# Transformer block: gated linear and forgetting attention, convolutional feed-forward, gated per-layer projection

A Trainium2 kernel in Tile, and a series of changes to it. Each change is traced through the code, then its result is given.

The kernel splits each float32 operand of its weight matmuls into a rounded `F32R` part and its remainder and forms three partial products in PSUM, using 6 `mm` banks and 2 `mx` banks. Weight units come in on the sync queue in program order, `unit` preparing up to two beyond the one that it returns, and `x_half` accumulates a 1024-column half for both 128-token blocks in four banks that `evac` drains one at a time. Generators in `mixers`, advanced by `pull`, weave attention and normalization work between the matmuls. Large activations share the 14 slots of tag `S8`, each 8 KiB per partition, and a slot returns when the last access of its tile is done. Semaphores between engines and DMAs are generated from the tile accesses, and the DRAM tiles `x1d` and `ppd` carry values across the feed-forward loop.

## The inputs

The reference program's inputs, by name, type and shape:

~~~text
x: float32 [1, 256, 2048]
p: float32 [1, 1, 256, 256]
w_in: float32 [1, 2048, 13336]
w_gla_lr: float32 [1, 16, 1024]
b_gla_lr: float32 [1, 1024]
gla_norm_g: float32 [1, 512]
b_forget: float32 [1, 8]
w_branch_gla: float32 [1, 2048, 2048]
w_branch_fox: float32 [1, 1024, 2048]
w_out: float32 [1, 2048, 2048]
ln1_g: float32 [1, 2048]
ln1_b: float32 [1, 2048]
w_gate: float32 [1, 2048, 5632]
w_up: float32 [1, 2048, 5632]
conv_w: float32 [1, 3, 5632]
conv_b: float32 [1, 5632]
w_down: float32 [1, 5632, 2048]
ln2_g: float32 [1, 2048]
ln2_b: float32 [1, 2048]
w_ple_gate: float32 [1, 2048, 2048]
w_ple_proj: float32 [1, 256, 2048]
~~~

## The kernel

This version passes the check below.

~~~python
from contextlib import ExitStack
import numpy as np
import concourse.bass as bass
import concourse.tile as tile
from concourse import mybir
from concourse._compat import with_exitstack
F32 = mybir.dt.float32
F32R = mybir.dt.float32r
BF16 = mybir.dt.bfloat16
U8 = mybir.dt.uint8
AF = mybir.ActivationFunctionType
ALU = mybir.AluOpType
AX = mybir.AxisListType
PSUM = bass.MemoryType.PSUM
DRAM = bass.MemoryType.DRAM
P = 128
D = 2048
S = 256
DFF = 5632
NF = DFF // P
H = 4
DK = 256
FH = 8
TAU = 16.0
ALPHA = 2 ** 0.25
LN_EPS = 1e-5
RMS_EPS = 1e-6
NEG = -1.0e30
NS = 1048
P_STAT = 5000
P_LN1 = (2000, 2000)
P_LN2 = (4000, 1000)
ZN_DVE = (0,)
GROWS = 96
FROWS = 104
OFF = dict(gq=0, gk=1024, gv=2048, gr=4096, glr=6144, fq=6160, fk=7184, fv=8208,
           ff=9232, ma=9240, mb=11288)
@with_exitstack
def tile_block(ctx: ExitStack, tc: tile.TileContext, wu, wfv, wpp, xT_in, x_in, pT_in, wlr,
               chan, gnorm, lng, ident_in, mask_in, cmask_in, sel_in, out):
    nc = tc.nc
    cst = ctx.enter_context(tc.tile_pool(name="cst", bufs=1))
    ring = ctx.enter_context(tc.tile_pool(name="ring", bufs=6))
    big = ctx.enter_context(tc.tile_pool(name="big", bufs=14))
    sm = ctx.enter_context(tc.tile_pool(name="sm", bufs=2))
    early = ctx.enter_context(ExitStack())
    ec = early.enter_context(tc.tile_pool(name="ec", bufs=1))
    pmm = ctx.enter_context(tc.tile_pool(name="pmm", bufs=6, space=PSUM))
    pmx = ctx.enter_context(tc.tile_pool(name="pmx", bufs=2, space=PSUM))
    dr = ctx.enter_context(tc.tile_pool(name="dr", bufs=1, space=DRAM))
    def s8(shape, dt=F32, name=None):
        return big.tile(shape, dt, tag="S8", name=name)
    def t1(name):
        return sm.tile([P, 256], F32, tag="t1", bufs=6, name=name)
    def t2(name):
        return sm.tile([P, 512], F32, tag="t2", bufs=6, name=name)
    def mmtile(name):
        return pmm.tile([P, 512], F32, tag="mm", name=name)
    def mxtile(name):
        return pmx.tile([P, 512], F32, tag="mx", name=name)
    def copy(o, i, scale=1.0):
        nc.scalar.activation(o, i, AF.Copy, bias=0.0, scale=scale)
    ctx.enter_context(tc.manual_schedule(engines={mybir.EngineType.SP}))
    nc.scalar.preload_act_table_set("natural_log_exp_and_others")
    warm = sm.tile([P, 512], BF16, tag="t1", bufs=6, name="warm")
    nc.vector.memset(warm, 0.0)
    pw_ = mmtile("warm_ps")
    for _ in range(9):
        nc.tensor.matmul(pw_, lhsT=warm[:, 0:P], rhs=warm, start=True, stop=True)
    n_prep = [0]
    ready = {}
    def prep():
        u = n_prep[0]
        n_prep[0] += 1
        his, los = [], []
        for h in range(2):
            raw = ring.tile([P, 1024], F32, tag="raw", bufs=4, name=f"raw{u}_{h}")
            nc.sync.dma_start(raw, wu[u, :, h * 1024:(h + 1) * 1024])
            hi = ring.tile([P, 1024], F32R, tag="hi", name=f"hi{u}_{h}")
            copy(hi, raw)
            lo = ring.tile([P, 1024], F32R, tag="lo", name=f"lo{u}_{h}")
            nc.vector.tensor_tensor(lo, raw, hi.bitcast(F32), ALU.subtract)
            his.append(hi)
            los.append(lo)
        ready[u] = (his, los)
    n_used = [0]
    NU = wu.shape[0]
    def unit():
        u = n_used[0]
        n_used[0] += 1
        while n_prep[0] < min(NU, u + 3):
            prep()
        return ready.pop(u)
    xT = [s8([P, 4, 512], F32R, name=f"xT{g}") for g in range(4)]
    def load_x(g, k0, k1):
        for k in range(k0, k1, 2):
            raw = t2("xraw").rearrange("p (k t) -> p k t", t=S)
            nc.sync.dma_start(raw, xT_in[:, 4 * g + k:4 * g + k + 2, :])
            copy(xT[g][:, k:k + 2, 0:256], raw)
            nc.vector.tensor_tensor(xT[g][:, k:k + 2, 256:512], raw,
                                    xT[g][:, k:k + 2, 0:256].bitcast(F32), ALU.subtract)
    chn = cst.tile([P, chan.shape[1]], F32, name="chn")
    c_blr, c_bf = 0, 8
    c_g1, c_b1, c_g2, c_b2 = 9, 25, 41, 57
    c_cw = 73
    c_cb = c_cw + 3 * NF
    ident = cst.tile([P, P], F32, name="ident")
    mask = ec.tile([P, 8, 256], U8, name="mask")
    cmask = ec.tile([P, 384], F32, name="cmask")
    sel = ec.tile([FROWS, FH], F32, name="sel")
    gnb = ec.tile([P, 512], F32, name="gnb")
    reset = ec.tile([P, 512], F32, name="reset")
    mhalf = cst.tile([P, 1], F32, name="mhalf")
    nc.gpsimd.memset(mhalf, -0.5)
    nc.gpsimd.memset(reset, 1.0)
    nc.gpsimd.memset(reset.rearrange("p (a b) -> p a b", b=128)[:, :, 0:1], 0.0)
    def load_consts():
        nc.sync.dma_start(ident, ident_in)
        nc.sync.dma_start(chn, chan)
        nc.sync.dma_start(sel, sel_in)
        nc.sync.dma_start(cmask, cmask_in)
    def load_consts2():
        nc.sync.dma_start(gnb, gnorm.broadcast_to([P, 512]))
        maskf = ring.tile([P, 8, P], F32, tag="raw", bufs=4, name="maskf")
        nc.sync.dma_start(maskf, mask_in)
        for t in range(2):
            nc.gpsimd.tensor_copy(mask[:, :, t * P:t * P + P], maskf)
    def w_unit(ps, hi, lo, act, kts, first, last, hoff=0):
        n = len(kts)
        for i, kt in enumerate(kts):
            a = act[kt // 4]
            w0 = (hoff + i) * P
            nc.tensor.matmul(ps, lhsT=hi[i // 8 if hoff == 0 else 0][:, w0 % 1024:w0 % 1024 + P],
                             rhs=a[:, kt % 4, :], start=first and i == 0, stop=False)
            nc.tensor.matmul(ps[:, 256:512],
                             lhsT=lo[i // 8 if hoff == 0 else 0][:, w0 % 1024:w0 % 1024 + P],
                             rhs=a[:, kt % 4, 0:256], start=False, stop=last and i == n - 1)
    def comb(ps, o, scale=1.0, m=P):
        tmp = t1("tmp")
        copy(tmp[:m], ps[:m, 256:512], scale)
        if scale == 1.0:
            nc.vector.tensor_tensor(o, ps[:m, 0:256], tmp[:m], ALU.add)
        else:
            nc.vector.scalar_tensor_tensor(o, ps[:m, 0:256], scale, tmp[:m],
                                           ALU.mult, ALU.add)
    def x_mm(banks, w, a, toks, first, last, cs=(0, 1)):
        hi, lo = w
        for t in toks:
            ah = a[:, t * P:t * P + P]
            al = a[:, 256 + t * P:256 + t * P + P]
            for i, (x, v) in enumerate(((ah, hi), (ah, lo), (al, hi))):
                for c in cs:
                    nc.tensor.matmul(banks[t][c], lhsT=x, rhs=v[:, c * 512:c * 512 + 512],
                                     start=first and i == 0, stop=last and i == 2)
    mixers = []
    def pull(n):
        for _ in range(n):
            while mixers:
                try:
                    next(mixers[0])
                    break
                except StopIteration:
                    mixers.pop(0)
    def x_half(name, act, K, evac, pulls=0, head=0, tail=0, mid=None, done=None):
        banks = [[mmtile(f"{name}_{t}{c}") for c in range(2)] for t in range(2)]
        n = K // 2
        def mm(i, w, toks, cs=(0, 1)):
            for j in range(2):
                kt = 2 * i + j
                x_mm(banks, (w[0][j], w[1][j]), act[kt // 4][:, kt % 4, :], toks,
                     kt == 0, kt == K - 1, cs)
        us = [unit() for _ in range(head)]
        for t in range(2):
            for i, w in enumerate(us):
                mm(i, w, (t,))
        for i in range(head, n - tail):
            mm(i, unit(), (0, 1))
            pull(pulls)
            if mid is not None and i == mid[1]:
                mid[0]()
        us = [unit() for _ in range(tail)]
        for t in range(2):
            for c in range(2):
                for i, w in enumerate(us):
                    mm(n - tail + i, w, (t,), (c,))
                evac(t, c, banks[t][c])
            if done is not None:
                done(t)
    def log_sigmoid(z, o, m, n):
        az = t2("az")
        nc.scalar.activation(az[:m, :n], z, AF.Abs, bias=0.0, scale=1.0)
        nc.scalar.activation(az[:m, :n], az[:m, :n], AF.Exp, bias=0.0, scale=-1.0)
        nc.scalar.activation(az[:m, :n], az[:m, :n], AF.Ln, bias=1.0, scale=1.0)
        nc.vector.scalar_tensor_tensor(o, z, 0.0, az[:m, :n], ALU.min, ALU.subtract)
    fv = s8([P, 2, 1024], name="fv")
    fch = ((0, 352), (352, 352), (704, 344))
    fbk = [[mmtile(f"fv_{t}{c}") for c in range(3)] for t in range(2)]
    def fv_prep(u):
        his, los = [], []
        for h in range(2):
            raw = ring.tile([P, NS], F32, tag="raw", bufs=4, name=f"fvraw{u}_{h}")
            hi = ring.tile([P, NS], F32R, tag="hi", name=f"fvhi{u}_{h}")
            lo = ring.tile([P, NS], F32R, tag="lo", name=f"fvlo{u}_{h}")
            for o, n in fch if u == 0 and h == 0 else ((0, NS),):
                e = slice(o, o + n)
                nc.sync.dma_start(raw[:, e], wfv[u, :, h, e])
                copy(hi[:, e], raw[:, e])
                nc.vector.tensor_tensor(lo[:, e], raw[:, e], hi[:, e].bitcast(F32), ALU.subtract)
            his.append(hi)
            los.append(lo)
        return his, los
    load_x(0, 0, 2)
    fvu = [fv_prep(0)]
    load_x(0, 2, 4)
    fvu.append(fv_prep(1))
    load_x(1, 0, 4)
    for u in range(8):
        hi, lo = fvu[u]
        for j in range(2):
            kt = 2 * u + j
            a = xT[kt // 4][:, kt % 4, :]
            for t in range(2):
                ah, al = a[:, t * P:t * P + P], a[:, 256 + t * P:256 + t * P + P]
                for i, (w, x) in enumerate(((hi[j], ah), (lo[j], ah), (hi[j], al))):
                    for c, (o, n) in enumerate(fch):
                        nc.tensor.matmul(fbk[t][c][:, 0:n], lhsT=x, rhs=w[:, o:o + n],
                                         start=kt == 0 and i == 0, stop=kt == 15 and i == 2)
        if u + 2 < 8:
            fvu.append(fv_prep(u + 2))
        if u == 1:
            load_x(2, 0, 4)
        elif u == 2:
            load_x(3, 0, 4)
        elif u == 4:
            load_consts()
    wraw = s8([GROWS, 1024], name="wraw")
    nc.gpsimd.memset(wraw, 0.0)
    for i in range(3):
        nc.sync.dma_start(wraw[32 * i:32 * i + 16], wlr)
    wS = s8([GROWS, 1024], F32R, name="wS")
    copy(wS, wraw)
    nc.vector.tensor_tensor(wS[64:80], wraw[64:80], wS[64:80].bitcast(F32), ALU.subtract)
    smp = mxtile("smp")
    for t in range(2):
        tk = t1("smtok")
        nc.gpsimd.memset(tk, 0.0)
        for i in range(3):
            copy(tk[:, 32 * i:32 * i + 16], fbk[t][2][:, 320:336])
        for i in range(4):
            copy(tk[:, P + 32 * i:P + 32 * i + 8], fbk[t][2][:, 336:344])
        nc.tensor.transpose(smp[:GROWS, t * P:t * P + P], tk[:, 0:GROWS], ident)
        nc.tensor.transpose(smp[:FROWS, 256 + t * P:256 + t * P + P], tk[:, P:P + FROWS], ident)
    for t in range(2):
        for c, (o, n) in enumerate(fch):
            n = min(n, 1024 - o)
            copy(fv[:, t, o:o + n], fbk[t][c][:, 0:n])
    fg = s8([P, 5, 256], F32R, name="fg")
    gS = fg[:GROWS, 0, :]
    copy(gS, smp[:GROWS, 0:256])
    nc.vector.tensor_tensor(gS[32:48], smp[32:48, 0:256], gS[32:48].bitcast(F32), ALU.subtract)
    fLb, fR = t1("fLb")[:FROWS], ec.tile([FROWS, 256], F32, name="fR")
    fL, ch = fg[:FROWS, 1, :], fg[:FROWS, 2, :]
    nc.gpsimd.memset(fLb, 0.0)
    nc.gpsimd.memset(fLb[0:8], 1.0)
    nc.gpsimd.memset(fLb[96:104], 1.0)
    nc.vector.tensor_copy(fL, fLb)
    nc.gpsimd.memset(fR, 0.0)
    nc.gpsimd.memset(fR[32:40], 1.0)
    nc.gpsimd.memset(fR[64:72], 1.0)
    zf = t2("zf")[:FROWS]
    nc.vector.tensor_scalar(zf[:, :256], smp[:FROWS, 256:512], chn[:FROWS, c_bf:c_bf + 1],
                            None, ALU.add)
    log_sigmoid(zf[:, :256], zf[:, 256:512], FROWS, 256)
    ones = t1("ones")
    nc.gpsimd.memset(ones, 1.0)
    nc.vector.tensor_tensor_scan(zf[:, :256], ones[:FROWS], zf[:, 256:512], 0.0,
                                 ALU.mult, ALU.add)
    copy(ch, zf[:, :256])
    chf = ch.bitcast(F32)
    copy(fL[32:40], zf[32:40, :256])
    nc.vector.tensor_tensor(fL[64:72], zf[64:72, :256], chf[64:72], ALU.subtract)
    nc.vector.tensor_scalar(fR[96:104], chf[96:104], -1.0, None, ALU.mult)
    nc.vector.tensor_tensor(fR[0:8], chf[0:8], zf[0:8, :256], ALU.subtract)
    gq, gk, gb = [s8([P, H, 512], name=n) for n in ("gq", "gk", "gb")]
    def gla_gates(h):
        psg = mxtile(f"psg{h}")
        for c in range(2):
            n = (2 * h + c) * P
            nc.tensor.matmul(psg[:, c * 256:c * 256 + 256], lhsT=wS[:, n:n + P],
                             rhs=gS, start=True, stop=True)
        z = t2("z")
        for c in range(2):
            nc.scalar.activation(z[:, c * 256:c * 256 + 256], psg[:, c * 256:c * 256 + 256],
                                 AF.Identity, scale=1.0,
                                 bias=chn[:, c_blr + 2 * h + c:c_blr + 2 * h + c + 1])
        g = t2("g")
        log_sigmoid(z, g, P, 512)
        nc.vector.tensor_tensor_scan(gb[:, h, :], reset, g, 0.0,
                                     ALU.mult, ALU.add)
    def gates_gen():
        for h in range(H):
            gla_gates(h)
            yield
    mixers.append(gates_gen())
    fq = s8([P, 8, 256], name="fq")
    fk = s8([P, 8, 256], name="fk")
    load_consts2()
    for nm, dst, sc in (("fq", fq, P ** -0.5), ("fk", fk, 1.0)):
        for n in range(8):
            hi, lo = unit()
            ps = mmtile(f"ps{nm}{n}")
            w_unit(ps, hi, lo, xT, range(16), True, True)
            comb(ps, dst[:, n, :], sc)
            pull(1)
    while mixers:
        pull(1)
    tc.keep_in_program_order(nc.scalar.preload_act_table_set("exp_and_others"))
    ofT = [s8([P, 4, 512], F32R, name=f"ofT{i}") for i in range(2)]
    def fox_gen():
        for h in range(FH):
            rh = fg[:FROWS, 3 + h % 2, :]
            nc.vector.tensor_scalar(rh, fR, sel[:, h:h + 1], None, ALU.mult)
            pl = mxtile(f"pl{h}")
            for t, (o, n) in enumerate(((256, 128), (0, 256))):
                nc.tensor.matmul(pl[:, o:o + 256], lhsT=fL[:, t * P:t * P + P], rhs=rh,
                                 start=True, stop=False)
                nc.tensor.matmul(pl[:, o:o + n], lhsT=fq[:, h, t * P:t * P + P],
                                 rhs=fk[:, h, 0:n], start=False, stop=True)
            lg = t2("lg")[:, 0:384]
            nc.vector.tensor_tensor(lg, pl[:, 0:384], cmask, ALU.add)
            st = sm.tile([P, 8], F32, tag="fst", name="fst")
            nc.vector.tensor_reduce(st[:, 0:1], lg[:, 256:384], AX.X, ALU.max, negate=True)
            nc.vector.tensor_reduce(st[:, 1:2], lg[:, 0:256], AX.X, ALU.max, negate=True)
            yield
            for t, (o, n) in enumerate(((256, 128), (0, 256))):
                nc.scalar.activation(lg[:, o:o + n], lg[:, o:o + n], AF.Exp,
                                     bias=st[:, t:t + 1], scale=1.0,
                                     accum_out=st[:, 2 + t:3 + t])
            nc.vector.reciprocal(st[:, 4:6], st[:, 2:4])
            for t, (o, n) in enumerate(((256, 128), (0, 256))):
                nc.vector.tensor_scalar(lg[:, o:o + n], lg[:, o:o + n], st[:, 4 + t:5 + t],
                                        None, ALU.mult)
            pt = mxtile(f"pt{h}")
            for i, d in enumerate((1, 2, 0)):
                nc.tensor.transpose(pt[:, d * P:d * P + P], lg[:, i * P:i * P + P], ident)
            pts = t2("pts")[:, 0:384]
            copy(pts, pt[:, 0:384])
            yield
            po = mxtile(f"po{h}")
            nc.tensor.matmul(po[:, 0:256], lhsT=fv[:, 0, h * P:h * P + P], rhs=pts[:, 0:256],
                             start=True, stop=False)
            nc.tensor.matmul(po[:, 128:256], lhsT=fv[:, 1, h * P:h * P + P],
                             rhs=pts[:, 256:384], start=False, stop=True)
            dst = ofT[h // 4][:, h % 4, :]
            copy(dst[:, 0:256], po[:, 0:256])
            nc.vector.tensor_tensor(dst[:, 256:512], po[:, 0:256],
                                    dst[:, 0:256].bitcast(F32), ALU.subtract)
            yield
    mixers.append(fox_gen())
    for nm, dst, sc in (("q", gq, 1.0 / 16.0), ("k", gk, 1.0)):
        for n in range(8):
            hi, lo = unit()
            ps = mmtile(f"ps{nm}{n}")
            w_unit(ps, hi, lo, xT, range(16), True, True)
            h, c = n // 2, n % 2
            comb(ps, dst[:, h, c * 256:c * 256 + 256], sc)
            pull(2)
    while mixers:
        pull(1)
    at = {}
    kq = s8([P, 4, 512], name="kq")
    nc.gpsimd.memset(kq, 0.0)
    kd, qd = [kq[:, i, :] for i in (0, 1)], [kq[:, i, :] for i in (2, 3)]
    at_all = s8([P, H, 384], name="at")
    nc.gpsimd.memset(at_all, 0.0)
    def a_gen():
        it = 0
        for h in range(H):
            q = gq[:, h, :]
            k = gk[:, h, :]
            b = gb[:, h, :]
            A = at[h] = at_all[:, h, :]
            for lev in range(9):
                if lev == 0:
                    kk, qq = k, q
                else:
                    L = 1 << lev
                    h2 = L // 2
                    kk, qq = kd[it % 2], qd[it % 2]
                    it += 1
                    v = lambda t: t.rearrange("p (n l) -> p n l", l=L)
                    e = t2("e")
                    mid = v(b)[:, :, h2 - 1:h2]
                    if lev < 8:
                        nc.vector.tensor_tensor(v(e), v(b), mid.broadcast_to([P, 512 // L, L]),
                                                ALU.subtract)
                        up = v(e)[:, :, h2:L]
                    else:
                        nc.vector.tensor_tensor(v(e)[:, :, 0:h2], v(b)[:, :, 0:h2],
                                                mid.broadcast_to([P, 2, h2]), ALU.subtract)
                        up = v(b)[:, :, h2:L]
                    nc.scalar.activation(v(e)[:, :, h2:L], up, AF.Exp, bias=0.0,
                                         scale=1.0 / TAU)
                    nc.scalar.activation(v(e)[:, :, 0:h2], v(e)[:, :, 0:h2], AF.Exp, bias=0.0,
                                         scale=-1.0 / TAU)
                    nc.vector.tensor_tensor(v(qq)[:, :, h2:L], v(q)[:, :, h2:L],
                                            v(e)[:, :, h2:L], ALU.mult)
                    nc.vector.tensor_tensor(v(kk)[:, :, 0:h2], v(k)[:, :, 0:h2],
                                            v(e)[:, :, 0:h2], ALU.mult)
                    yield
                pa = mxtile(f"pa{h}_{lev}")
                if lev < 8:
                    for t in range(2):
                        for c in range(2):
                            o = c * 256 + t * P
                            nc.tensor.matmul(pa[:, t * P:t * P + P], lhsT=kk[:, o:o + P],
                                             rhs=qq[:, o:o + P], start=c == 0, stop=c == 1)
                    nc.vector.copy_predicated(A[:, 0:256], mask[:, lev, :], pa[:, 0:256])
                else:
                    for c in range(2):
                        o = c * 256
                        nc.tensor.matmul(pa[:, 0:P], lhsT=kk[:, o:o + P],
                                         rhs=qq[:, o + P:o + 2 * P], start=c == 0, stop=c == 1)
                    copy(A[:, 256:384], pa[:, 0:P])
                yield
    mixers.append(a_gen())
    vg = [s8([P, 2, 2, 512], name=f"vg{h}") for h in range(H)]
    for nh in range(2):
        def ev_v(t, c, ps, nh=nh):
            copy(vg[2 * nh + c][:, 0, t, :], ps)
        x_half(f"gv{nh}", xT, 16, ev_v, pulls=2)
    for nh in range(2):
        def ev_r(t, c, ps, nh=nh):
            th = t2("th")
            nc.scalar.activation(th, ps, AF.Tanh, bias=0.0, scale=0.5)
            nc.vector.scalar_tensor_tensor(th, th, 1.0, ps, ALU.add, ALU.mult)
            nc.vector.scalar_tensor_tensor(vg[2 * nh + c][:, 1, t, :], th, 0.5, gnb,
                                           ALU.mult, ALU.mult)
        x_half(f"gr{nh}", xT, 16, ev_r, pulls=2)
    oT = [None] * H
    def o_gen():
        for h in range(H):
            oT[h] = s8([P, 4, 512], F32R, name=f"oT{h}")
            for t in range(2):
                po = mxtile(f"go{h}_{t}")
                if t == 0:
                    nc.tensor.matmul(po, lhsT=at[h][:, 0:128], rhs=vg[h][:, 0, 0, :],
                                     start=True, stop=True)
                else:
                    nc.tensor.matmul(po, lhsT=at[h][:, 256:384], rhs=vg[h][:, 0, 0, :],
                                     start=True, stop=False)
                    nc.tensor.matmul(po, lhsT=at[h][:, 128:256], rhs=vg[h][:, 0, 1, :],
                                     start=False, stop=True)
                sq = t2("sq")
                st = sm.tile([P, 2], F32, tag="gst", name="gst")
                nc.scalar.activation(sq, po, AF.Square, bias=0.0, scale=1.0,
                                     accum_out=st[:, 0:1])
                nc.vector.tensor_scalar(st[:, 0:1], st[:, 0:1], 1.0 / 512, RMS_EPS,
                                        ALU.mult, ALU.add)
                nc.gpsimd.tensor_tensor(st[:, 1:2], st[:, 0:1], mhalf, ALU.pow)
                og = t2("og")
                nc.vector.scalar_tensor_tensor(og, po, st[:, 1:2], vg[h][:, 1, t, :],
                                               ALU.mult, ALU.mult)
                yield
                pt = mxtile(f"gt{h}_{t}")
                for i in range(4):
                    nc.tensor.transpose(pt[:, i * P:i * P + P], og[:, i * P:i * P + P], ident)
                split_T(pt, oT[h], t)
                yield
    def split_T(pt, dst, t):
        p3 = pt.rearrange("p (k t) -> p k t", t=P)
        hi = dst[:, :, t * P:t * P + P]
        copy(hi, p3)
        nc.vector.tensor_tensor(dst[:, :, 256 + t * P:256 + t * P + P], p3,
                                hi.bitcast(F32), ALU.subtract)
    mixers.append(o_gen())
    sg = [s8([P, 8, 256], name=f"sg{i}") for i in range(4)]
    for n in range(32):
        hi, lo = unit()
        ps = mmtile(f"psm{n}")
        w_unit(ps, hi, lo, xT, range(16), True, True)
        dst = sg[n // 8][:, n % 8, :]
        comb(ps, dst)
        nc.scalar.activation(dst, dst, AF.Tanh, bias=0.0, scale=0.5)
        pull(1)
    while mixers:
        pull(1)
    early.close()
    late = ctx.enter_context(tc.tile_pool(name="late", bufs=1))
    mT = [s8([P, 4, 512], F32R, name=f"mT{i}") for i in range(4)]
    fhl = None
    for n in range(16):
        hi, lo = unit()
        psa = mmtile(f"psa{n}")
        w_unit(psa, hi, lo, oT, range(16), True, True)
        if n % 2 == 0:
            fhl = unit()
        psb = mmtile(f"psb{n}")
        j = n % 2
        w_unit(psb, fhl[0][j:j + 1], fhl[1][j:j + 1], ofT, range(8), True, True)
        ya = t1("ya")
        yb = t1("yb")
        comb(psa, ya)
        comb(psb, yb)
        nc.vector.scalar_tensor_tensor(ya, sg[n // 8][:, n % 8, :], 1.0, ya,
                                       ALU.add, ALU.mult)
        nc.vector.scalar_tensor_tensor(yb, sg[2 + n // 8][:, n % 8, :], 1.0, yb,
                                       ALU.add, ALU.mult)
        nc.vector.tensor_tensor(ya, ya, yb, ALU.add)
        dst = mT[n // 4][:, n % 4, :]
        copy(dst[:, 0:256], ya, 0.5)
        nc.vector.scalar_tensor_tensor(dst[:, 256:512], ya, 0.5, dst[:, 0:256].bitcast(F32),
                                       ALU.mult, ALU.subtract)
    x1d = dr.tile([2, P, 2048], F32, name="x1d")
    ppd = dr.tile([2, P, 2048], F32, name="ppd")
    def ln_out(zs, stats, t, act_out, cg, cb, nm, prio):
        z = zs[t]
        mv = sm.tile([P, 8], F32, tag="mv", name="mv")
        with tc.high_priority(P_STAT):
            nc.vector.bn_aggr(mv[:, 0:2], stats[t])
            nc.vector.tensor_scalar(mv[:, 2:3], mv[:, 1:2], LN_EPS, None, ALU.add)
            nc.gpsimd.tensor_tensor(mv[:, 3:4], mv[:, 2:3], mhalf, ALU.pow)
            nc.vector.tensor_scalar(mv[:, 4:5], mv[:, 0:1], -1.0, mv[:, 3:4], ALU.mult, ALU.mult)
        with tc.high_priority(prio):
            for g in range(4):
                zc = z[:, g * 512:g * 512 + 512]
                if g in ZN_DVE:
                    nc.vector.tensor_scalar(zc, zc, mv[:, 0:1], mv[:, 3:4], ALU.subtract,
                                            ALU.mult)
                else:
                    nc.scalar.activation(zc, zc, AF.Identity, scale=mv[:, 3:4], bias=mv[:, 4:5])
                pt = mxtile(f"pt{nm}{t}{g}")
                for i in range(4):
                    nc.tensor.transpose(pt[:, i * P:i * P + P], zc[:, i * P:i * P + P], ident)
                y = t2("lny").rearrange("p (k t) -> p k t", t=P)
                for i in range(4):
                    kt = 4 * g + i
                    gc, bc = chn[:, cg + kt:cg + kt + 1], chn[:, cb + kt:cb + kt + 1]
                    src = pt[:, i * P:i * P + P]
                    if i % 2:
                        nc.scalar.activation(y[:, i, :], src, AF.Identity, scale=gc, bias=bc)
                    else:
                        nc.vector.tensor_scalar(y[:, i, :], src, gc, bc, ALU.mult, ALU.add)
                hi = act_out[g][:, :, t * P:t * P + P]
                copy(hi, y)
                nc.vector.tensor_tensor(act_out[g][:, :, 256 + t * P:256 + t * P + P], y,
                                        hi.bitcast(F32), ALU.subtract)
    def residual(name, act, K, zs, stats, mid, done):
        for nh in range(2):
            def ev(t, c, ps, nh=nh):
                g = 2 * nh + c
                zc = zs[t][:, g * 512:g * 512 + 512]
                with tc.high_priority(P_STAT):
                    nc.vector.scalar_tensor_tensor(zc, zc, ALPHA, ps, ALU.mult, ALU.add)
                    nc.vector.bn_stats(stats[t][:, g, :], zc)
            x_half(f"{name}{nh}", act, K, ev, tail=2 if nh == 1 else 0, mid=(mid[nh], 4 if nh == 0 else K // 2 - 5),
                   done=done if nh == 1 else None)
    def affine(zs, gb_, after):
        for t in range(2):
            for g in range(4):
                zc = zs[t][:, g * 512:g * 512 + 512]
                nc.vector.tensor_tensor(zc, zc, gb_[0][:, g * 512:g * 512 + 512], ALU.mult)
                yield
                nc.vector.tensor_tensor(zc, zc, gb_[1][:, g * 512:g * 512 + 512], ALU.add)
                yield
            after(t)
    def load_gain(li):
        gb_ = [s8([P, 2048], name=f"lnb{li}{i}") for i in range(2)]
        for i in range(2):
            nc.sync.dma_start(gb_[i], lng[2 * li + i].broadcast_to([P, 2048]))
        return gb_
    def ple_prep(half):
        w = [s8([P, 2048], F32R, name=f"pw{half}{i}") for i in range(2)]
        pt_ = s8([P, 2, 512], F32R, name=f"pTs{half}")
        pTs = [pt_[:, k, :] for k in range(2)]
        for k in range(2):
            raw = ring.tile([P, 1024], F32, tag="raw", bufs=4, name=f"praw{half}{k}")
            nc.sync.dma_start(raw, wpp[half, :, k * 1024:k * 1024 + 1024])
            o = slice(k * 1024, k * 1024 + 1024)
            copy(w[0][:, o], raw)
            nc.vector.tensor_tensor(w[1][:, o], raw, w[0][:, o].bitcast(F32), ALU.subtract)
        pT = t2("pTr").rearrange("p (k t) -> p k t", t=S)
        nc.sync.dma_start(pT, pT_in)
        for k in range(2):
            copy(pTs[k][:, 0:256], pT[:, k, :])
            nc.vector.tensor_tensor(pTs[k][:, 256:512], pT[:, k, :],
                                    pTs[k][:, 0:256].bitcast(F32), ALU.subtract)
        return w, pTs
    def ple_proj(half, w, pTs):
        banks = [[mmtile(f"pp{half}{t}{c}") for c in range(2)] for t in range(2)]
        for k in range(2):
            o = slice(k * 1024, k * 1024 + 1024)
            x_mm(banks, (w[0][:, o], w[1][:, o]), pTs[k], (0, 1), k == 0, k == 1)
        return banks
    def ple_store(half, banks):
        for t in range(2):
            for c in range(2):
                o = t2("ppo")
                copy(o, banks[t][c])
                nc.gpsimd.dma_start(ppd[t, :, half * 1024 + c * 512:half * 1024 + c * 512 + 512], o)
    z1 = [s8([P, 2048], name=f"z1{t}") for t in range(2)]
    st1 = [sm.tile([P, 4, 6], F32, tag=f"st1{t}", bufs=1, name=f"st1{t}") for t in range(2)]
    gain = [None, None]
    def mid1():
        for t in range(2):
            nc.sync.dma_start(z1[t], x_in[t])
    x1T = [s8([P, 4, 512], F32R, name=f"x1T{g}") for g in range(4)]
    pb, pq = [], []
    def done1(t):
        if t == 1:
            for h in range(2):
                pb.append(ple_proj(h, *pq[h]))
                ple_store(h, pb[h])
        ln_out(z1, st1, t, x1T, c_g1, c_b1, "l1", P_LN1[t])
    residual("wo", mT, 16, z1, st1, (mid1, lambda: pq.extend([ple_prep(0), ple_prep(1)])), done1)
    gain[0] = load_gain(0)
    mixers.append(affine(z1, gain[0], lambda t: nc.gpsimd.dma_start(x1d[t], z1[t])))
    tc.keep_in_program_order(nc.scalar.preload_act_table_set("gelu_apprx_tanh_and_others"))
    gp = [late.tile([P, 258], F32, name=f"gp{i}") for i in range(2)]
    for i in range(2):
        nc.gpsimd.memset(gp[i][:, 0:2], 0.0)
    hT = [None] * 11
    def lt(shape, dt, name):
        return late.tile(shape, dt, name=name)
    for n in range(NF):
        if n % 4 == 0:
            hT[n // 4] = (s8 if n < 40 else lt)([P, 4, 512], F32R, name=f"hT{n // 4}")
        hi, lo = unit()
        psg = mmtile(f"psg{n}")
        w_unit(psg, hi, lo, x1T, range(16), True, True)
        g = gp[n % 2]
        comb(psg, g[:, 2:258])
        cw = [chn[:, c_cw + j * NF + n:c_cw + j * NF + n + 1] for j in range(3)]
        y = t1("yc")
        nc.vector.tensor_scalar(y, g[:, 2:258], cw[2], chn[:, c_cb + n:c_cb + n + 1],
                                ALU.mult, ALU.add)
        nc.vector.scalar_tensor_tensor(y, g[:, 1:257], cw[1], y, ALU.mult, ALU.add)
        nc.vector.scalar_tensor_tensor(y, g[:, 0:256], cw[0], y, ALU.mult, ALU.add)
        nc.scalar.activation(y, y, AF.Gelu_apprx_tanh, bias=0.0, scale=1.0)
        hi, lo = unit()
        psu = mmtile(f"psu{n}")
        w_unit(psu, hi, lo, x1T, range(16), True, True)
        u = t1("up")
        comb(psu, u)
        nc.vector.tensor_tensor(y, y, u, ALU.mult)
        dst = hT[n // 4][:, n % 4, :]
        copy(dst[:, 0:256], y)
        nc.vector.tensor_tensor(dst[:, 256:512], y, dst[:, 0:256].bitcast(F32), ALU.subtract)
        pull(1)
    z2 = [s8([P, 2048], name=f"z2{t}") for t in range(2)]
    st2 = [sm.tile([P, 4, 6], F32, tag=f"st2{t}", bufs=1, name=f"st2{t}") for t in range(2)]
    def mid2():
        for t in range(2):
            nc.sync.dma_start(z2[t], x1d[t])
        gain[1] = load_gain(1)
    x2T = [s8([P, 4, 512], F32R, name=f"x2T{g}") for g in range(4)]
    pb, pq = [], []
    def done2(t):
        ln_out(z2, st2, t, x2T, c_g2, c_b2, "l2", P_LN2[t])
    residual("dn", hT, NF, z2, st2, (mid2, lambda: None), done2)
    pp = [s8([P, 2048], name=f"ppk{t}") for t in range(2)]
    mixers.append(affine(z2, gain[1], lambda t: None))
    def mid3():
        for t in range(2):
            nc.sync.dma_start(pp[t], ppd[t])
    for nh in range(2):
        def ev_o(t, c, ps, nh=nh):
            m = 256 if nh == t == c == 1 else 512
            th = t2("tho")
            r = t2("res")
            for a in range(0, 512, m):
                e = slice(a, a + m)
                o = nh * 1024 + c * 512 + a
                nc.scalar.activation(th[:, e], ps[:, e], AF.Tanh, bias=0.0, scale=0.5)
                nc.vector.scalar_tensor_tensor(th[:, e], th[:, e], 1.0,
                                               pp[t][:, o:o + m],
                                               ALU.add, ALU.mult)
                nc.vector.scalar_tensor_tensor(r[:, e], th[:, e], 0.5, z2[t][:, o:o + m],
                                               ALU.mult, ALU.add)
                nc.sync.dma_start(out[t, :, o:o + m], r[:, e])
        x_half(f"pg{nh}", x2T, 16, ev_o, pulls=3, head=2 if nh == 0 else 0,
               tail=2 if nh == 1 else 0, mid=(mid3, 4) if nh == 0 else None)
    assert n_used[0] == NU, (n_used[0], NU)
def _wst(w):
    k, n = w.shape
    kt, nt = k // P, n // P
    per = 2048 // (kt * P)
    a = w.reshape(kt, P, nt // per, per, P).transpose(2, 1, 3, 0, 4)
    return a.reshape(nt // per, P, 2048)
def _xst(w):
    k, n = w.shape
    a = w.reshape(k // 256, 2, P, n // 1024, 1024).transpose(3, 0, 2, 1, 4)
    return a.reshape((k // 256) * (n // 1024), P, 2048)
def _chan(v):
    return v.reshape(-1, P).T
def _layout(i):
    w_in = i["w_in"][0]
    c = lambda nm, n: w_in[:, OFF[nm]:OFF[nm] + n]
    bg, bf = _wst(i["w_branch_gla"][0]), _wst(i["w_branch_fox"][0])
    br = []
    for n in range(16):
        br.append(bg[n:n + 1])
        if n % 2 == 0:
            br.append(bf[n // 2:n // 2 + 1])
    gu = np.stack([_wst(i["w_gate"][0]), _wst(i["w_up"][0])], 1).reshape(2 * NF, P, 2048)
    wu = np.concatenate(
        [_wst(c("fq", 1024)), _wst(c("fk", 1024)), _wst(c("gq", 1024)),
         _wst(c("gk", 1024)), _xst(c("gv", 2048)), _xst(c("gr", 2048)),
         _wst(c("ma", 2048)), _wst(c("mb", 2048))] + br
        + [_xst(i["w_out"][0]), gu, _xst(i["w_down"][0]),
           _xst(i["w_ple_gate"][0])], 0)
    wfv = np.concatenate([c("fv", 1024), c("glr", 16), c("ff", 8)], 1)
    wfv = wfv.reshape(8, 2, P, NS).transpose(0, 2, 1, 3)
    x = i["x"][0]
    bfo = np.zeros((P, 1), np.float32)
    for r in range(0, P, 32):
        bfo[r:r + 8, 0] = i["b_forget"][0]
    chan = np.concatenate(
        [_chan(i["b_gla_lr"][0]), bfo, _chan(i["ln1_g"][0]), _chan(i["ln1_b"][0]),
         _chan(i["ln2_g"][0]), _chan(i["ln2_b"][0])]
        + [_chan(i["conv_w"][0][j]) for j in range(3)] + [_chan(i["conv_b"][0])], 1)
    lng = np.stack([i["ln1_g"], i["ln1_b"], i["ln2_g"], i["ln2_b"]])
    s = np.arange(P)[:, None]
    t = np.arange(P)[None, :]
    masks = [s == t]
    for lev in range(1, 8):
        L = 1 << lev
        masks.append((s // L == t // L) & (s % L < L // 2) & (t % L >= L // 2))
    mask = np.stack(masks, 1).astype(np.float32)
    caus = np.where(np.arange(P)[None, :] <= np.arange(P)[:, None], 0.0, NEG).astype(np.float32)
    cmask = np.concatenate([np.zeros((P, P), np.float32), caus, caus], 1)
    sel = np.zeros((FROWS, FH), np.float32)
    for h in range(FH):
        sel[h::32, h] = 1.0
    return dict(wu=wu, wfv=wfv, wpp=_xst(i["w_ple_proj"][0]), xT=x.T.reshape(16, P, S).transpose(1, 0, 2),
                x=x.reshape(2, P, D), pT=i["p"][0, 0].T.reshape(2, P, S).transpose(1, 0, 2),
                wlr=i["w_gla_lr"][0], chan=chan, gnorm=i["gla_norm_g"], lng=lng,
                ident=np.eye(P, dtype=np.float32), mask=mask, cmask=cmask, sel=sel)
def kernel(**inputs):
    import concourse.bacc as _bacc
    from concourse.bass_utils import run_bass_kernel_spmd as _run
    host = _layout({k: np.asarray(v) for k, v in inputs.items()})
    nc = _bacc.Bacc("TRN2", target_bir_lowering=False, num_devices=1)
    arrays, args = {}, []
    for name, a in host.items():
        a = np.ascontiguousarray(a)
        arrays[f"in_{name}_dram"] = a
        args.append(nc.dram_tensor(f"in_{name}_dram", a.shape, mybir.dt.from_np(a.dtype),
                                   kind="ExternalInput").ap())
    o = nc.dram_tensor("out_0_dram", (2, P, D), F32, kind="ExternalOutput").ap()
    with tile.TileContext(nc) as tc:
        tile_block(tc, *args, o)
    r = _run(nc, [arrays], core_ids=[0])
    return r.results[0]["out_0_dram"].reshape(1, S, D)
~~~

## The check

Each version is built for the chip and then run in the instruction-level simulator with its race detector on. The run must end, and the outputs must be finite and agree with the reference within bounds. A version can fail by a data race (a PSUM bank conflict among them), a semaphore race, a deadlock, NaN or inf, wrong values, a read of memory that it has not written, or a refusal by the build. The simulator fills memory that was never written with NaN and refuses most reads of bytes that still belong to an earlier tile. Tile gives a tile its slot at its first write; tiles of one tag take their slots in the order in which the code first writes them, while other ready work may be reordered; a deadlock over slots is found when the kernel is built.

## Change 1, to the kernel above

~~~diff
--- before.py
+++ after.py
@@ -673,7 +673,7 @@
                 o = nh * 1024 + c * 512 + a
                 nc.scalar.activation(th[:, e], ps[:, e], AF.Tanh, bias=0.0, scale=0.5)
                 nc.vector.scalar_tensor_tensor(th[:, e], th[:, e], 1.0,
-                                               pp[t][:, o:o + m],
+                                               pp[nh][:, t, c * 512 + a:c * 512 + a + m],
                                                ALU.add, ALU.mult)
                 nc.vector.scalar_tensor_tensor(r[:, e], th[:, e], 0.5, z2[t][:, o:o + m],
                                                ALU.mult, ALU.add)
~~~

The operand that `ev_o` reads from `pp` is now indexed by column half, token block and column within the half, instead of by token block and full column. Two things are to be checked: whether the three-index slice fits the shape with which the `pp` tiles are declared, and whether `pp[nh]` holds, as `mid3` fills it, the half `nh` for both token blocks.

The tiles come from `pp = [s8([P, 2048], name=f"ppk{t}") for t in range(2)]`, and `s8` hands the shape unchanged to `big.tile`. Each has two axes: 128 partitions and 2048 columns. The new operand `pp[nh][:, t, c * 512 + a:c * 512 + a + m]` carries three indices. `ev_o` is first called from `x_half` of `pg0`, where `tail` is 0, with nh = t = c = 0, so m = 512 and a = 0. The operand becomes `pp[0][:, 0, 0:512]`: the colon takes the partitions, 0 takes the column axis, and `0:512` has no axis left to apply to.

In `mid3`, `nc.sync.dma_start(pp[t], ppd[t])` fills `pp[t]` with all 2048 columns of token block t. `pp[nh]` is therefore token block nh and not column half nh, which is a second fault. That one concerns only values, which appear when the kernel runs. The index is evaluated while the build traces `ev_o`, so it is met first and the trace ends at that operand.

Verdict: the build refuses it.

Result: the version was refused by the build.

~~~text
IndexError: too many indices for AP: access pattern is 2-dimensional, but 3 were indexed
  line 752, in kernel: tile_block(tc, *args, o)
  line 681, in tile_block: x_half(f"pg{nh}", x2T, 16, ev_o, pulls=3, head=2 if nh == 0 else 0,
  line 186, in x_half: evac(t, c, banks[t][c])
  line 676, in ev_o: pp[nh][:, t, c * 512 + a:c * 512 + a + m],
~~~

## Change 2, to the kernel above

~~~diff
--- before.py
+++ after.py
@@ -512,7 +512,7 @@
         nc.vector.scalar_tensor_tensor(dst[:, 256:512], ya, 0.5, dst[:, 0:256].bitcast(F32),
                                        ALU.mult, ALU.subtract)
     x1d = dr.tile([2, P, 2048], F32, name="x1d")
-    ppd = dr.tile([2, P, 2048], F32, name="ppd")
+    ppd = dr.tile([2, P, 1024], F32, name="ppd")
     def ln_out(zs, stats, t, act_out, cg, cb, nm, prio):
         z = zs[t]
         mv = sm.tile([P, 8], F32, tag="mv", name="mv")
@@ -604,16 +604,19 @@
     def mid1():
         for t in range(2):
             nc.sync.dma_start(z1[t], x_in[t])
+        gain[0] = load_gain(0)
     x1T = [s8([P, 4, 512], F32R, name=f"x1T{g}") for g in range(4)]
     pb, pq = [], []
     def done1(t):
         if t == 1:
-            for h in range(2):
-                pb.append(ple_proj(h, *pq[h]))
-                ple_store(h, pb[h])
+            pb.extend(ple_proj(0, *pq[0]))
         ln_out(z1, st1, t, x1T, c_g1, c_b1, "l1", P_LN1[t])
-    residual("wo", mT, 16, z1, st1, (mid1, lambda: pq.extend([ple_prep(0), ple_prep(1)])), done1)
-    gain[0] = load_gain(0)
+    residual("wo", mT, 16, z1, st1, (mid1, lambda: pq.append(ple_prep(0))), done1)
+    for t in range(2):
+        for c in range(2):
+            o = t2("ppo")
+            copy(o, pb[t][c])
+            nc.gpsimd.dma_start(ppd[t, :, c * 512:c * 512 + 512], o)
     mixers.append(affine(z1, gain[0], lambda t: nc.gpsimd.dma_start(x1d[t], z1[t])))
     tc.keep_in_program_order(nc.scalar.preload_act_table_set("gelu_apprx_tanh_and_others"))
     gp = [late.tile([P, 258], F32, name=f"gp{i}") for i in range(2)]
@@ -656,13 +659,18 @@
     x2T = [s8([P, 4, 512], F32R, name=f"x2T{g}") for g in range(4)]
     pb, pq = [], []
     def done2(t):
+        if t == 1:
+            pb.extend(ple_proj(1, *pq[0]))
         ln_out(z2, st2, t, x2T, c_g2, c_b2, "l2", P_LN2[t])
-    residual("dn", hT, NF, z2, st2, (mid2, lambda: None), done2)
-    pp = [s8([P, 2048], name=f"ppk{t}") for t in range(2)]
+    residual("dn", hT, NF, z2, st2, (mid2, lambda: pq.append(ple_prep(1))), done2)
+    pp = [s8([P, 2, 1024], name=f"ppk{i}") for i in range(2)]
+    for t in range(2):
+        for c in range(2):
+            copy(pp[1][:, t, c * 512:c * 512 + 512], pb[t][c])
     mixers.append(affine(z2, gain[1], lambda t: None))
     def mid3():
         for t in range(2):
-            nc.sync.dma_start(pp[t], ppd[t])
+            nc.sync.dma_start(pp[0][:, t, :], ppd[t])
     for nh in range(2):
         def ev_o(t, c, ps, nh=nh):
             m = 256 if nh == t == c == 1 else 512
@@ -673,7 +681,7 @@
                 o = nh * 1024 + c * 512 + a
                 nc.scalar.activation(th[:, e], ps[:, e], AF.Tanh, bias=0.0, scale=0.5)
                 nc.vector.scalar_tensor_tensor(th[:, e], th[:, e], 1.0,
-                                               pp[t][:, o:o + m],
+                                               pp[nh][:, t, c * 512 + a:c * 512 + a + m],
                                                ALU.add, ALU.mult)
                 nc.vector.scalar_tensor_tensor(r[:, e], th[:, e], 0.5, z2[t][:, o:o + m],
                                                ALU.mult, ALU.add)
~~~

The second half of the PLE projection moves into the down-projection residual and reaches `pp[1]` without `ppd`, and `load_gain(0)` moves into `mid1`. Two things are to be checked: whether the 14 `S8` slots suffice in the new order of first writes around `load_gain(0)` and `ple_prep(1)`, and whether `pp[0]` and `pp[1]` hold their column halves for both token blocks when `ev_o` reads them.

The branch loop uses 14 `S8` tiles: `sg` 4, `oT` 4, `ofT` 2, `mT` 4. The first ten have no later reader, so `mid1` reaches 4 + 2 + 2 = 8 and `ple_prep(0)` 11. At `done1(0)` the tail's kt 12 to 15 need only `mT[3]`: 1 + 2 + 2 + 3 + 4 = 12 with `x1T`. `hT[4]` makes 13; `affine` ends at n = 16; `hT[9]` makes 4 + 10 = 14. In `mid2`, `z2` and the gains replace `x1T`. `ple_prep(1)` comes at i = 17, where kt 35 ends `hT[8]`. `hT[9]`, `z2`, gains, projection, `x2T` and `pp` total 1 + 2 + 2 + 3 + 4 + 2 = 14, so the slots suffice.

The `ppo` loop stores half 0 for both t and c, all 1024 columns of each `ppd[t]`, and `mid3` loads `pp[0][:, t, :]`. Four ScalarE copies bring half 1 from PSUM into `pp[1]`. `mid3` runs at i = 4 of `pg0`, before its first `evac`, so `pp[nh][:, t, c * 512 + a:c * 512 + a + m]` reads column `o` of block t.

Verdict: it passes the check.

Result: the version passed the check.

## Change 3, on top of change 2

This one passes the check and is taken as given; later changes start from it.

~~~diff
--- before.py
+++ after.py
@@ -592,12 +592,6 @@
             o = slice(k * 1024, k * 1024 + 1024)
             x_mm(banks, (w[0][:, o], w[1][:, o]), pTs[k], (0, 1), k == 0, k == 1)
         return banks
-    def ple_store(half, banks):
-        for t in range(2):
-            for c in range(2):
-                o = t2("ppo")
-                copy(o, banks[t][c])
-                nc.gpsimd.dma_start(ppd[t, :, half * 1024 + c * 512:half * 1024 + c * 512 + 512], o)
     z1 = [s8([P, 2048], name=f"z1{t}") for t in range(2)]
     st1 = [sm.tile([P, 4, 6], F32, tag=f"st1{t}", bufs=1, name=f"st1{t}") for t in range(2)]
     gain = [None, None]
~~~

## Change 4, on top of change 3

~~~diff
--- before.py
+++ after.py
@@ -675,7 +675,7 @@
                 o = nh * 1024 + c * 512 + a
                 nc.scalar.activation(th[:, e], ps[:, e], AF.Tanh, bias=0.0, scale=0.5)
                 nc.vector.scalar_tensor_tensor(th[:, e], th[:, e], 1.0,
-                                               pp[nh][:, t, c * 512 + a:c * 512 + a + m],
+                                               pp[t][:, o:o + m],
                                                ALU.add, ALU.mult)
                 nc.vector.scalar_tensor_tensor(r[:, e], th[:, e], 0.5, z2[t][:, o:o + m],
                                                ALU.mult, ALU.add)
~~~

The operand that `ev_o` reads from `pp` is now chosen by token block `t` and sliced by the full column range `o:o + m`. Two things are to be checked: whether the two-index slice of a `[P, 2, 1024]` tile selects `m` columns matching `th[:, e]`, and whether `pp[t]` holds token block `t` as `mid3` and the copies from `pb` fill it.

The version it starts from declares `pp = [s8([P, 2, 1024], name=f"ppk{i}") for i in range(2)]`, three axes: 128 partitions, 2 token blocks, 1024 columns. The new operand `pp[t][:, o:o + m]` gives two indices, so `o:o + m` falls on the token-block axis and not on the columns. The first call of `ev_o` comes from `x_half` of `pg0`, whose `tail` is 0, with nh = t = c = 0. Then o = 0 and m = 512, and the slice asks for entries 0 to 511 of an axis that has entries 0 and 1 only. Even that whole axis would hold 2 × 1024 values, against the 512 columns of `th[:, e]`.

`mid3` writes `pp[0][:, t, :]` from `ppd[t]`, and the copies from `pb` fill `pp[1][:, t, ...]`. `pp[0]` is column half 0 and `pp[1]` column half 1, each for both token blocks, so choosing by `t` is a second fault. It would touch values only when the kernel runs. The slice is evaluated while the build traces `ev_o`, and the build stops there.

Verdict: the build refuses it.

Result: the version was refused by the build.

~~~text
IndexError: slice (Some(0), Some(512), None) for dimension 1 is out of range [0, 2] for [128, 2, 1024]
  line 754, in kernel: tile_block(tc, *args, o)
  line 683, in tile_block: x_half(f"pg{nh}", x2T, 16, ev_o, pulls=3, head=2 if nh == 0 else 0,
  line 186, in x_half: evac(t, c, banks[t][c])
  line 678, in ev_o: pp[t][:, o:o + m],
~~~
